# A change to a kernel

A Trainium2 kernel in Tile. Each change is traced through the code before it is run; then its result is given, and at the end why.

## The inputs

From the reference program:

~~~python
D_MODEL = 1024
BATCH = 1
SEQ = 256
DEPTH = 2
CONV_CH = D_MODEL // 2
CONV_WIDTH = 31
DIFF_QK_DIM = 64
DIFF_V_DIM = 2 * DIFF_QK_DIM
DIFF_HEADS = D_MODEL // 256
MOBA_HEAD_DIM = 64
MOBA_HEADS = D_MODEL // 128
MOBA_BLOCK = 256
MOBA_TOPK = 3
MOBA_Q_CHUNK = 32
ATTN_Q_BLOCK = 128
D_FF = 4 * D_MODEL
ROPE_THETA = 10000.0
N_BRANCHES = 3
LN_EPS = 1e-5
NEG = -1e30
DEEPNORM_ALPHA = (2.0 * DEPTH) ** 0.25
DEEPNORM_BETA = (8.0 * DEPTH) ** -0.25
COLS_CONV = 2 * CONV_CH
COLS_DIFF_QK = 2 * DIFF_HEADS * DIFF_QK_DIM
COLS_DIFF_V = DIFF_HEADS * DIFF_V_DIM
COLS_MOBA = MOBA_HEADS * MOBA_HEAD_DIM
COLS_GATE = N_BRANCHES * D_MODEL
IN_COLS = COLS_CONV + 2 * COLS_DIFF_QK + COLS_DIFF_V + 3 * COLS_MOBA + COLS_GATE
DEPTH_2 = 1
N_HEADS = 8
HEAD_DIM = 64
ATTN_WIDTH = N_HEADS * HEAD_DIM
KV_RANK = 128
IDX_HEADS = 8
IDX_DIM = 64
TOPK_MAX = 256
Q_BLOCK = 128
CHUNK = 128
GMLP_GROUPS = 4
GMLP_GROUP_DIM = 128
GMLP_WIDTH = GMLP_GROUPS * GMLP_GROUP_DIM
NUM_BUCKETS = 32
def setup_inputs(seed=0):
    out = dict(first_inputs(seed))
    for name, value in second_inputs(seed + 1).items():
        if name != "x":
            out[name + "_2"] = value
    return out
def setup_inputs(seed=0):
    import zlib
    import numpy as np
    out = dict(_drawn_inputs(seed))
    spreads = {}
    factors = {'b_gate': 5.037,
     'conv_b': 4.14,
     'conv_ln_g': 10.295,
     'conv_ln_b': 4.185,
     'lam_q1': 5.681,
     'lam_k1': 2.8,
     'lam_q2': 3.899,
     'lam_k2': 5.542,
     'diff_subln_g': 4.717,
     'b_ff1': 3.237,
     'kv_norm_g_2': 64.0,
     'ln_v_g_2': 162.52,
     'ln_v_b_2': 63.808,
     'b_spatial_2': 143.972,
     'norm1_g_2': 3.248,
     'norm2_g_2': 16.386,
     'router_group_b_2': 20.917,
     'router_expert_b_2': 50.815,
     'final_norm_g_2': 200.0,
     'rel_bias_2': 5.256}
    for name, (base, spread) in spreads.items():
        noise = np.random.default_rng([zlib.crc32(name.encode()), seed]).standard_normal(out[name].shape)
        drawn = base * np.exp(spread * noise) if base else spread * noise
        out[name] = __import__('jax').numpy.asarray(drawn.astype(out[name].dtype))
    for name, factor in factors.items():
        out[name] = (out[name] * factor).astype(out[name].dtype)
    return out
~~~

## The kernel

This version passes the check below. Parts that the changes do not touch are left out, as marked.

~~~python
import math
from contextlib import ExitStack
import numpy as np
import concourse.bass as bass
import concourse.tile as tile
from concourse import mybir
from concourse._compat import with_exitstack
F32 = mybir.dt.float32
F32R = mybir.dt.float32r
BF16 = mybir.dt.bfloat16
I32 = mybir.dt.int32
U32 = mybir.dt.uint32
AF = mybir.ActivationFunctionType
OP = mybir.AluOpType
AX = mybir.AxisListType.X
PSUM = bass.MemoryType.PSUM
T = 256
D = 1024
DEPTH = 2
NEG = -1e30
ALPHA = (2.0 * DEPTH) ** 0.25
CAP = 64
NE = 32
def _tm(w):
    k, n = w.shape
    kk = 2048 // n
    return [w[i * kk * 128:(i + 1) * kk * 128].reshape(kk, 128, n).transpose(1, 0, 2).reshape(128, 2048)
            for i in range(k // (128 * kk))]
def _fm(w):
    k, n = w.shape
    nk = k // 128
# ... lines 32 to 100 left out
def _colpack(p, second):
    parts, off = [], 0
    def put(name, a):
        nonlocal off
        full = np.zeros((128, a.shape[1]), np.float32)
# ... lines 106 to 130 left out
def _rowpack(p):
# ... lines 132 to 150 left out
    put("rb", np.concatenate([p["router_group_b_2"][0], np.full(4, -3e38, np.float32), p["router_expert_b_2"][0]]))
# ... lines 152 to 157 left out
def _constpack():
    parts, off = [], 0
    def put(name, a):
        nonlocal off
        full = np.zeros((128, a.shape[1]), np.float32)
        full[:a.shape[0]] = a
        parts.append(full)
# ... lines 165 to 182 left out
def _pack(inputs):
# ... lines 184 to 186 left out
    return {
# ... lines 188 to 194 left out
        "xt": x.reshape(2, 128, D).transpose(1, 0, 2).reshape(128, 2048),
# ... lines 196 to 198 left out
def net_kernel(ctx: ExitStack, tc: tile.TileContext, ws, wgu, wdn, cols, cols2, rows, cons, xt, xf, out, dbg=None):
    nc = tc.nc
    V, S, G, PE, SP = nc.vector, nc.scalar, nc.gpsimd, nc.tensor, nc.sync
    dbg = dbg or (lambda name, ap: None)
    cp = ctx.enter_context(tc.tile_pool(name="cp", bufs=1))
    wrp = ctx.enter_context(tc.tile_pool(name="wrp", bufs=3))
    sp = ctx.enter_context(tc.tile_pool(name="sp", bufs=2))
    wsp = ctx.enter_context(tc.tile_pool(name="wsp", bufs=6))
    up = ctx.enter_context(tc.tile_pool(name="up", bufs=16))
    pp = ctx.enter_context(tc.tile_pool(name="pp", bufs=2, space=PSUM))
    def U(name, dt=F32):
        return up.tile([128, 1024], dt, tag="u", name=name)
    def B(name, tag, dt=F32):
        return pp.tile([128, 512], dt, tag="tm" if tag == "tm" else "w", name=name, bufs=4)
    def sm(name, n, dt=F32, bufs=None):
        size, nb = next(c for c in ((96, 16), (384, 8), (512, 6)) if n <= c[0])
        t = sp.tile([128, size], dt, tag=f"s{size}", name=name, bufs=nb)
        return t[:, :n]
# ... lines 217 to 228 left out
    G.memset(wt, 0.0)
    oneb = cp.tile([128, 128], BF16, name="oneb")
    V.memset(oneb, 1.0)
    def warm(n):
        ps = B("warm", "w")
        for _ in range(n):
            PE.matmul(ps[:, 0:128], oneb, oneb, start=True, stop=True)
    warm(48)
# ... lines 237 to 247 left out
    ident = con("id", 128)
# ... lines 249 to 253 left out
    def row(name, tile_ap=None):
        o, n = _ROWS[name]
        t = U("row") if tile_ap is None else tile_ap
        SP.dma_start(t[:, :n], bass.AP(tensor=rows.tensor, offset=rows.offset + o, ap=[[0, 128], [1, n]]))
        return t[:, :n]
    def rstd(var, eps, n, scale=None):
        a = sm("rs_a", 16)
        if scale is None:
            V.tensor_scalar(a[:, :n], var, eps, None, op0=OP.add)
        else:
            V.tensor_scalar(a[:, :n], var, scale, eps, op0=OP.mult, op1=OP.add)
        r = sm("rs_r", 16, bufs=4)
        G.tensor_tensor(r[:, :n], a[:, :n], expo[:, :n], op=OP.pow)
        return r[:, :n]
    def rstd_rows(ss, eps):
        r = sm("rs_r", 16)
        G.tensor_tensor(r[:, 1:2], ss, epsd[:, 0:1] if eps == 1e-5 else epsd[:, 1:2], op=OP.add)
        G.tensor_tensor(r[:, 0:1], r[:, 1:2], expo[:, 0:1], op=OP.pow)
        return r[:, 0:1]
    def row32(name):
        r = row(name)
        S.activation(r, r, AF.Copy, scale=32.0)
# ... lines 276 to 278 left out
    ND = len(sources)
    qmap = [(u, r) for u in range(ND) for r in range(sources[u][1])]
    raws, quarts, last_low = {}, {}, []
    LA = 2
    NU0, NU1 = 5, 4
    def load(u):
        if u < ND and u not in raws:
            n = sources[u][1]
            t = wrp.tile([128, 4096], F32, tag="raw", name="raw")
            if u > 1:
                SP.dma_start(t[:, :n * 1024], sources[u][0])
            else:
                for r in range(n):
                    if u == 0 and r % 2 == 0:
                        SP.dma_start(X0[r // 2], xf[:, r * 512:(r + 2) * 512])
                    SP.dma_start(t[:, r * 1024:(r + 1) * 1024], sources[u][0][:, r * 1024:(r + 1) * 1024])
            if u == 1:
                SP.dma_start(ct, cons[:, :192])
                SP.dma_start(ct2, cons[:, 192:CW])
                SP.dma_start(pt, cols)
            raws[u] = t
# ... lines 300 to 307 stand in the diff
        raw = raws[u][:, r * 1024:(r + 1) * 1024]
# ... lines 309 to 328 stand in the diff
        xsrc += [wdn[p][:, r * 1024:(r + 1) * 1024] for r in range(4)]
    ring = ["u"] * NU0 + ["b"] * NB + ["r"] * 12 + ["wh", "wl"] * 6 + ["u"] * NU1
    xq = []
    def ahead_x(n):
        while len(xq) < min(n, len(xsrc)):
            i = len(xq)
            j = i % len(ring)
            if ring[j] == "r":
                j -= NU0 + NB
                if j % 4 == 0:
                    state["raw"] = wrp.tile([128, 4096], F32, tag="raw", name="rawx")
                t = state["raw"][:, (j % 4) * 1024:(j % 4 + 1) * 1024]
# ... lines 341 to 347 left out
            xq.append(t)
    def split2(h, l, src, scale=None):
        if scale is None:
            S.activation(h, src, AF.Copy)
            V.tensor_tensor(l, src, h.bitcast(F32), op=OP.subtract)
        else:
            S.activation(h, src, AF.Copy, scale=scale)
            V.scalar_tensor_tensor(l, src, scale, h.bitcast(F32), op0=OP.mult, op1=OP.subtract)
    class FM:
        def __init__(self, n, name):
            self.H = [U(name + "h", F32R) for _ in range(n)]
            self.L = [U(name + "l", F32R) for _ in range(n)]
        def h(self, k):
            return self.H[k // 4][:, (k % 4) * 256:(k % 4 + 1) * 256]
        def l(self, k):
            return self.L[k // 4][:, (k % 4) * 256:(k % 4 + 1) * 256]
    def mm3(o, lh, ll, rh, rl, first, last):
        PE.matmul(o, lh, rh, start=first, stop=False)
        PE.matmul(o, lh, rl, start=False, stop=False)
        PE.matmul(o, ll, rh, start=False, stop=last)
    def dense_fm(x, nt, nk, done, side=None):
        per = 1024 // (nk * 128)
        bank = None
        for q in range(nt // per):
            wh, wl = quarter()
            for j in range(per):
                n = q * per + j
                if n % 2 == 0:
                    bank = B("fm", "fm")
                o = bank[:, (n % 2) * 256:(n % 2 + 1) * 256]
                for k in range(nk):
                    c = (j * nk + k) * 128
                    mm3(o, wh[:, c:c + 128], wl[:, c:c + 128], x.h(k), x.l(k), k == 0, k == nk - 1)
                if n % 2 == 1 or n == nt - 1:
# ... lines 382 to 409 stand in the diff
                if side and k in (3, 5):
                    side()
            done(banks[0], 0)
# ... lines 413 to 437 stand in the diff
                q2.append(quarter())
                for t in range(2):
# ... lines 440 to 447 stand in the diff
            if k < nk - hold:
                for t in range(2):
                    tm_tile(x, banks[t], t, k0 + k, w[0], w[1], first and k == 0, False)
            else:
                qs.append((k, w))
                tm_tile(x, banks[0], 0, k0 + k, w[0], w[1], first and k == 0, k == nk - 1)
        if done:
            done(0)
# ... lines 456 to 496 stand in the diff
        q = [qr[64 * j:64 * j + 64, c] for j in range(2)]
        k = [kr[64 * j:64 * j + 64, c] for j in range(2)]
        mask = mneg3 if sel is None else sel
        for t, kc, masked in ((0, slice(0, 128), True), (1, slice(0, 256), True)) if sel is not None else (
                (0, slice(0, 128), True), (1, slice(0, 128), False), (1, slice(128, 256), True)):
            o = slice(t * 128 + kc.start, t * 128 + kc.stop)
            for j in range(2):
                PE.matmul(ps[j][:, o], q[j][:, t * 128:(t + 1) * 128], k[j][:, kc], start=True, stop=not masked)
            for j in range(2):
# ... lines 506 to 508 left out
    def softmax(src, sums):
        nm = sm("nm", 2, bufs=4)
        V.tensor_reduce(nm[:, 0:1], src[:, 0:128], AX, OP.max, negate=True)
        V.tensor_reduce(nm[:, 1:2], src[:, 128:384], AX, OP.max, negate=True)
        p = sm("pexp", 384, bufs=4)
        S.activation(p[:, 0:128], src[:, 0:128], AF.Exp, bias=nm[:, 0:1], accum_out=sums[:, 0:1])
        S.activation(p[:, 128:384], src[:, 128:384], AF.Exp, bias=nm[:, 1:2], accum_out=sums[:, 1:2])
        return p
    def probs_t(a):
        ps = B("pt", "at")
        PE.transpose(ps[:, 0:128], a[:, 0:128], ident)
        PE.transpose(ps[:, 128:256], a[:, 128:256], ident)
        PE.transpose(ps[:, 256:384], a[:, 256:384], ident)
        at = sm("aT", 384)
        S.activation(at, ps[:, 0:384], AF.Copy)
        return at
    def pv_fm(o, at, v, i):
        v = [[v[:, t * 512 + (2 * i + j) * 64:t * 512 + (2 * i + j + 1) * 64] for t in range(2)] for j in range(2)]
        for oc, t, ac in ((slice(0, 128), 0, slice(0, 128)), (slice(128, 256), 0, slice(128, 256)),
                          (slice(128, 256), 1, slice(256, 384))):
            for j in range(2):
                PE.matmul(o[64 * j:64 * j + 64, oc], v[j][t], at[j][:, ac],
                          start=t == 0, stop=oc.start == 0 or t == 1)
    cosn, sinn = con("cos", 256), con("sin", 256)
    def rope_done(dst, scale):
        rr = {}
        def f(bank, i):
# ... lines 536 to 546 left out
            G.tensor_tensor(r[:, 0:256], t1[:, 0:256], t2[:, 256:512], op=OP.subtract)
            G.tensor_tensor(r[:, 256:512], t1[:, 256:512], t2[:, 0:256], op=OP.add)
# ... lines 549 to 558 left out
    def step(jobs):
        if jobs:
            try:
                next(jobs[0])
            except StopIteration:
                jobs.pop(0)
    def pump_attn(n=1):
        for _ in range(n):
            step(attn_jobs)
    def pump(n=1):
        for _ in range(n):
# ... lines 570 to 572 left out
    RATES = dict(dq=(0, 2), dk=(3, 0), mq=(0, 4), mk=(2, 2), g1=(2, 4), yb=(2, 4), g2=(2, 4),
                 yc=(0, 4), g0=(2, 4), qi=(4, 0), q=(5, 0), u=(5, 0), gb=(4, 0), pb=(4, 0), ga=(4, 0))
    due = [0, 0]
    def pace(name):
        def f():
            for i, jobs in enumerate((side_jobs, attn_jobs)):
# ... lines 579 to 583 left out
    def two(*jobs):
        jobs = list(jobs)
        while jobs:
            for j in list(jobs):
                try:
                    next(j)
                except StopIteration:
                    jobs.remove(j)
                yield
# ... lines 593 to 599 left out
    tabd = tc.dram_tile([8, 128, 256], F32, name="tabd")
    def prepare():
        V.tensor_copy(identb, ident)
# ... lines 603 to 606 left out
        G.memset(expo, -0.5)
        G.memset(epsd[:, 0:1], 1e-5 * D)
        G.memset(epsd[:, 1:2], 1e-6 * D)
# ... lines 610 to 614 left out
        for l in range(DEPTH):
            lr = sm("lamr", 256)
            row(f"lam{l}", lr)
# ... lines 618 to 625 left out
            V.tensor_tensor(lam[:, l:l + 1], le[:, 0:1], le[:, 1:2], op=OP.subtract)
            V.tensor_scalar(sgc[:, l:l + 1], col(f"sg{l}"), 1.0 - li, None, op0=OP.mult)
        G.memset(hpad[:, :, 0:30], 0.0)
    arena, used = cp.tile([128, 704], F32, name="arena"), [0]
    vec = arena[:, 0:384]
    def biases():
        buck = sm("buck", 384)
        SP.dma_start(buck, cons[:, CW:])
        psb = B("vec", "at")
        PE.matmul(psb[0:8, 0:384], col("rel", 0, 8)[0:32], buck[0:32], start=True, stop=True)
        V.tensor_copy(vec[0:8], psb[0:8, 0:384])
    def bands():
        for part, m0 in enumerate((255, 127)):
            o = vec[0:8, 0:384]
            src = bass.AP(tensor=o.tensor, offset=o.offset + m0, ap=[o.ap[0], [-1, 128], [1, 128]])
            SP.dma_start(tabd[:, :, part * 128:(part + 1) * 128], src)
    R = [None, None]
    X = FM(2, "x")
    ahead(1)
    for h in range(2):
        V.tensor_copy(X.H[h], X0[h])
        V.tensor_tensor(X.L[h], X0[h], X.H[h].bitcast(F32), op=OP.subtract)
        split(2 * h)
        split(2 * h + 1)
    late = None
    for l in range(DEPTH):
# ... lines 652 to 658 left out
        dense_v(x, take_v(vd), late=late, n2=512, done2=take_v(vm))
# ... lines 660 to 666 left out
        def diff_job(part, l=l, dq=dq, dk=dk, vd=vd, yb=yb, obd=obd):
            for h in range(part, 4, 2):
                ps = scores(dq, dk, h)
                yield
                sums = sm("dsum", 4)
# ... lines 672 to 677 left out
                for t, c in ((0, slice(0, 128)), (1, slice(128, 384))):
                    S.activation(p[1][:, c], p[1][:, c], AF.Copy, scale=rc[:, 2 + t:3 + t])
                    V.scalar_tensor_tensor(a[:, c], p[0][:, c], rc[:, t:t + 1], p[1][:, c],
                                           op0=OP.mult, op1=OP.subtract)
                yield
                at = probs_t(a)
                yield
                if h % 2 == 0:
                    obd[h // 2] = B("dpv", "at")
# ... lines 687 to 690 left out
                PE.matmul(o[:, 0:128], at[:, 0:128], v0, start=True, stop=True)
                PE.matmul(o[:, 128:256], at[:, 128:256], v0, start=True, stop=False)
                PE.matmul(o[:, 128:256], at[:, 256:384], v1, start=False, stop=True)
                yield
                if h % 2 == 0:
                    continue
                c2 = slice((h // 2) * 512, (h // 2 + 1) * 512)
                osb, on, ss = sm("osb", 512), sm("on", 512), sm("oss", 4)
                S.activation(osb, ob, AF.Copy)
                for a in range(4):
                    c = slice(a * 128, (a + 1) * 128)
                    S.activation(on[:, c], osb[:, c], AF.Square, accum_out=ss[:, a:a + 1])
                r = rstd(ss, 1e-5, 4, scale=1.0 / 128)
                yield
                for a in range(4):
                    c = slice(a * 128, (a + 1) * 128)
                    S.activation(on[:, c], osb[:, c], AF.Copy, scale=r[:, a:a + 1])
                yield
                ps = B("ot", "at")
                for a in range(4):
                    PE.transpose(ps[:, a * 128:(a + 1) * 128], on[:, a * 128:(a + 1) * 128], ident)
                split2(yb.H[0][:, c2], yb.L[0][:, c2], ps, scale=sgc[:, l:l + 1])
                yield
        asb = U("asb")
        def take_a(bank, i):
            S.activation(asb[:, i * 512:(i + 1) * 512], bank, AF.Copy, scale=0.5)
# ... lines 717 to 724 left out
        def conv_job(l=l, ya=ya):
            acc = U("cacc")
            for c in range(4):
                o = acc[:, c * 256:(c + 1) * 256]
                V.tensor_scalar(o, hpad[:, c, 0:256], col(f"cw{l}", c * 31), col(f"cb{l}", c), op0=OP.mult, op1=OP.add)
                for j in range(1, 31):
                    V.scalar_tensor_tensor(o, hpad[:, c, j:j + 256], col(f"cw{l}", c * 31 + j), o,
                                           op0=OP.mult, op1=OP.add)
                    if j % 4 == 0:
                        yield
            cn = U("cn")
            for t in range(2):
                ps = B("ct", "at")
                for c in range(4):
                    PE.transpose(ps[:, c * 128:(c + 1) * 128],
                                 acc[:, c * 256 + t * 128:c * 256 + (t + 1) * 128], ident)
# ... lines 741 to 745 left out
                V.tensor_scalar(cn[:, t * 512:(t + 1) * 512], ps, mv[:, 0:1], r, op0=OP.subtract, op1=OP.mult)
                yield
            for hp in range(2):
                ps = B("cb", "at")
                for c2 in range(2):
                    for t in range(2):
                        c = hp * 2 + c2
                        PE.transpose(ps[:, c2 * 256 + t * 128:c2 * 256 + (t + 1) * 128],
                                     cn[:, t * 512 + c * 128:t * 512 + (c + 1) * 128], ident)
                th = sm("cth", 512)
                z = sm("cz", 512)
                for c2 in range(2):
                    c = hp * 2 + c2
                    s = slice(c2 * 256, (c2 + 1) * 256)
# ... lines 760 to 763 left out
                s = slice(hp * 512, (hp + 1) * 512)
                split2(ya.H[0][:, s], ya.L[0][:, s], z)
                yield
        side_jobs.append(conv_job())
        dense_fm(x, 4, 8, rope_done(dq, 0.125), pace("dq"))
        dense_fm(x, 4, 8, rope_done(dk, 1.0), pace("dk"))
        attn_jobs.append(two(diff_job(0), diff_job(1)))
# ... lines 771 to 774 left out
        def moba_job(part, mq=mq, mk=mk, vm=vm, yc=yc, obm=obm):
            for i in range(part, 4, 2):
                ps = scores(mq, mk, i)
                yield
                p = []
                for j in range(2):
                    sums, rc = sm("msum", 2), sm("mrec", 2)
                    p.append(softmax(ps[j], sums))
                    V.reciprocal(rc, sums)
                    for t, c in ((0, slice(0, 128)), (1, slice(128, 384))):
                        S.activation(p[j][:, c], p[j][:, c], AF.Copy, scale=rc[:, t:t + 1])
                    yield
                at = []
                for j in range(2):
                    at.append(probs_t(p[j]))
                    yield
                if i % 2 == 0:
                    obm[i // 2] = B("mpv", "at")
                ob = obm[i // 2]
                pv_fm(ob[:, (i % 2) * 256:(i % 2 + 1) * 256], at, vm, i)
                if i % 2 == 1:
                    s = slice((i // 2) * 512, (i // 2 + 1) * 512)
                    split2(yc.H[0][:, s], yc.L[0][:, s], ob)
                yield
        attn_jobs.append(two(moba_job(0), moba_job(1)))
        m = [U("m"), U("m")]
        M = None
        for bi, (br, y) in enumerate(((1, yb), (2, yc), (0, ya))):
            gt = [U("gt"), U("gt")]
            def take_gate(bank, i, gt=gt, br=br):
                for a in range(2):
                    n = 2 * i + a
                    S.activation(gt[n // 4][:, (n % 4) * 256:(n % 4 + 1) * 256], bank[:, a * 256:(a + 1) * 256],
                                 AF.Tanh, scale=0.5, bias=bgh[:, l * 24 + br * 8 + n:l * 24 + br * 8 + n + 1])
            dense_fm(x, 8, 8, take_gate, pace(("g1", "g2", "g0")[bi]))
# ... lines 810 to 812 left out
            else:
                drain()
                M = FM(2, "M")
            def take_y(bank, i, gt=gt, bi=bi):
# ... lines 817 to 823 left out
                if bi == 2:
                    s = slice((i % 2) * 512, (i % 2 + 1) * 512)
                    split2(M.H[i // 2][:, s], M.L[i // 2][:, s], d, scale=0.5)
            dense_fm(y, 8, 4, take_y, pace(("yb", "yc", "yc")[bi]))
        banks = [[B("acc", "tm") for _ in range(2)] for _ in range(2)]
        if l == 0:
            R = [U("r"), U("r")]
            for t in range(2):
                SP.dma_start(R[t], xt[:, t * 1024:(t + 1) * 1024])
# ... lines 833 to 853 stand in the diff
        for i in range(9):
            if i < 8:
                nh = FM(1, "hid")
                def take_h(bank, j, nh=nh, i=i):
                    r = sm("hr", 512)
                    for a in range(2):
                        n = i * 4 + 2 * j + a
                        S.activation(r[:, a * 256:(a + 1) * 256], bank[:, a * 256:(a + 1) * 256], AF.Relu,
                                     bias=col(f"bf1{l}", n))
                    V.tensor_tensor(r, r, r, op=OP.mult)
                    s = slice(j * 512, (j + 1) * 512)
                    split2(nh.H[0][:, s], nh.L[0][:, s], r)
                if i == 0:
                    pre = U("pre")
                    def take_pre(bank, t, pre=pre):
                        S.activation(pre[:, t * 512:(t + 1) * 512], bank, AF.Copy)
                    dense_v(X, take_pre, tags="w", late=late)
                    for j in range(2):
                        bank = B("pt", "w")
                        for a in range(2):
                            for t in range(2):
                                c = t * 512 + (2 * j + a) * 128
                                PE.transpose(bank[:, a * 256 + t * 128:a * 256 + (t + 1) * 128], pre[:, c:c + 128], ident)
                        take_h(bank, j)
                else:
                    dense_fm(X, 4, 8, take_h)
# ... lines 880 to 883 left out
            if i and i < 8:
                dense_rows(hid, banks, 0, 4, i == 1)
            if i < 8:
                hid = nh
        last = l == DEPTH - 1
        if last:
            par2.extend([U("p2a"), U("p2b")])
            SP.dma_start(par2[0], cols2[:, 0:1024])
            SP.dma_start(par2[1][:, :cols2.shape[1] - 1024], cols2[:, 1024:])
# ... lines 893 to 920 stand in the diff
        S.activation(b, src, AF.Copy)
        S.activation(a, src, AF.Square)
        V.tensor_scalar(a, a, 0.044715, 1.0, op0=OP.mult, op1=OP.add)
# ... lines 924 to 930 stand in the diff
    def norm_v(t):
        v = sm("gv", 512)
        gelu2(v, vn[:, t * 512:(t + 1) * 512], 512)
        st = sm("cst", 6)
        V.bn_stats(st, v)
        mv = sm("cmv", 2)
        V.bn_aggr(mv, st)
        r = rstd(mv[:, 1:2], 1e-6, 1, scale=0.25)
        rh = sm("rh", 1)
        V.tensor_scalar(rh, r, 0.5, None, op0=OP.mult)
        V.tensor_scalar(v, v, mv[:, 0:1], rh, op0=OP.subtract, op1=OP.mult)
        G.tensor_tensor(v, v, lvg, op=OP.mult)
        G.tensor_tensor(vn[:, t * 512:(t + 1) * 512], v, lvb, op=OP.add)
    ckt = U("ckt")
    cks, kit, kif, cTT = (ckt[:, i * 256:(i + 1) * 256] for i in range(4))
    witm = cp.tile([128, 16], F32, name="witm")
    Kh, v2 = U("Kh"), U("v2")
    ckss = sm("ckss", 2)
    def take_ck(bank, t):
        c = slice(t * 128, (t + 1) * 128)
        S.activation(cks[:, c], bank[:, 0:128], AF.Copy)
        S.activation(sm("cksq", 128), bank[:, 0:128], AF.Square, accum_out=ckss[:, t:t + 1])
        V.tensor_copy(kit[:, c].rearrange("p (a d) -> p a d", a=2),
# ... lines 954 to 959 stand in the diff
            c = slice(t * 128, (t + 1) * 128)
            S.activation(cks[:, c], cks[:, c], AF.Copy, scale=r[:, t:t + 1])
        yield
        yield
        ps = B("ck", "at")
        for t in range(2):
            c = slice(t * 128, (t + 1) * 128)
            PE.transpose(ps[:, t * 128:(t + 1) * 128], cks[:, c], ident)
            PE.transpose(ps[:, 256 + t * 128:256 + (t + 1) * 128], kit[:, c], ident)
        S.activation(cTT, ps[:, 0:256], AF.Copy, scale=col("kvg"))
        S.activation(kif, ps[:, 256:512], AF.Copy)
        yield
        yield
        for hp in range(2):
            ps = B("kh", "at")
            for a in range(2):
                PE.matmul(ps[:, a * 256:(a + 1) * 256], col("wuk", (hp * 2 + a) * 128, 128), cTT, start=True, stop=True)
            S.activation(Kh[:, hp * 512:(hp + 1) * 512], ps, AF.Copy)
            yield
        for t in range(2):
            ps = B("v2", "at")
            PE.matmul(ps, cTT[:, t * 128:(t + 1) * 128], col("wuv", 0, 512), start=True, stop=True)
            S.activation(v2[:, t * 512:(t + 1) * 512], ps, AF.Copy)
            yield
        G.tensor_tensor(wsm[:, 0:512].rearrange("p (g i) -> p g i", g=4),
                        col("wsp", 0, 512).rearrange("p (g i) -> p g i", g=4),
                        con("tril", 128)[:, None, :].to_broadcast([128, 4, 128]), op=OP.mult)
        for t in range(2):
            norm_v(t)
            yield
    side_jobs.append(ckv_job())
    qif, qf = U("qif"), U("qf")
    selm = Y(192).bitcast(BF16)
    def take_to(dst, scale=1.0):
        def f(bank, i):
            S.activation(dst[:, i * 512:(i + 1) * 512], bank, AF.Copy, scale=scale)
        return f
    dense_fm(x, 4, 8, take_to(qif), pace("qi"))
    def index_job():
        acc = U("iacc")[:, :384]
        for i in range(4):
            ps = [B("ix", "tm"), B("ix", "tm")]
# ... lines 1002 to 1007 left out
            for j in range(2):
# ... lines 1009 to 1011 left out
                for t, cc in ((0, slice(0, 128)), (1, slice(128, 384))):
# ... lines 1013 to 1017 left out
                yield
        V.tensor_tensor(acc[:, 0:128], acc[:, 0:128], con("mneg", 128), op=OP.add)
        V.tensor_tensor(acc[:, 256:384], acc[:, 256:384], con("mneg", 128), op=OP.add)
        for r in range(8):
            for cc in (slice(0, 128), slice(128, 384)):
# ... lines 1023 to 1025 left out
            yield
        V.tensor_scalar(acc, acc, -2e38, NEG, op0=OP.is_gt, op1=OP.mult)
        V.tensor_tensor(selm, acc, mneg3, op=OP.add)
        yield
    side_jobs.append(index_job())
# ... lines 1031 to 1036 left out
    def gmlp_job():
        for gp in range(2):
            ps = B("sp", "at")
            for a in range(2):
                g = gp * 2 + a
                for t in range(2):
                    PE.matmul(ps[:, a * 256 + t * 128:a * 256 + (t + 1) * 128],
                              vn[:, t * 512 + g * 128:t * 512 + (g + 1) * 128], wsm[:, g * 128:(g + 1) * 128],
                              start=True, stop=True)
            v = sm("gv", 512)
            V.tensor_tensor(v.rearrange("p (g t i) -> p g t i", g=2, t=2), ps.rearrange("p (g t i) -> p g t i", g=2, t=2),
                            bsr[:, gp * 256:(gp + 1) * 256].rearrange("p (g i) -> p g i", g=2)[:, :, None, :]
                            .to_broadcast([128, 2, 2, 128]), op=OP.add)
            s = slice(gp * 512, (gp + 1) * 512)
            V.tensor_tensor(v, v, uf[:, s], op=OP.mult)
            split2(yb2.H[0][:, s], yb2.L[0][:, s], v, scale=0.5)
            yield
    ob2 = {}
    def attn2_job(part0):
        for i in range(part0, 4, 2):
            ps = scores(qf, Kh, i, selm)
            s = [sm("s2", 384), sm("s2", 384)]
            for j in range(2):
                for part in range(3):
                    cc = slice(part * 128, (part + 1) * 128)
                    V.tensor_tensor(s[j][:, cc], ps[j][:, cc], bandv[part][:, 2 * i + j, :], op=OP.add)
            yield
            p = []
            for j in range(2):
                sums, rc = sm("msum", 2), sm("mrec", 2)
                p.append(softmax(s[j], sums))
                V.reciprocal(rc, sums)
                for t, cc in ((0, slice(0, 128)), (1, slice(128, 384))):
                    S.activation(p[j][:, cc], p[j][:, cc], AF.Copy, scale=rc[:, t:t + 1])
                yield
            at = []
            for j in range(2):
                at.append(probs_t(p[j]))
                yield
            if i % 2 == 0:
                ob2[i // 2] = B("mpv", "at")
            ob = ob2[i // 2]
            pv_fm(ob[:, (i % 2) * 256:(i % 2 + 1) * 256], at, v2, i)
            if i % 2 == 1:
                sl = slice((i // 2) * 512, (i // 2 + 1) * 512)
                split2(ya2.H[0][:, sl], ya2.L[0][:, sl], ob)
            yield
    side_jobs.insert(0, gmlp_job())
    side_jobs.append(two(attn2_job(0), attn2_job(1)))
    m = [U("m"), U("m")]
    for bi, y in enumerate((yb2, ya2)):
# ... lines 1088 to 1091 left out
        if bi == 1:
            drain()
            M = FM(2, "M")
            ahead_x(NU0 + NB)
        def take_y2(bank, i, gt=gt, bi=bi):
# ... lines 1097 to 1100 left out
            else:
                V.scalar_tensor_tensor(g, g, 1.0, bank, op0=OP.add, op1=OP.mult)
                V.tensor_tensor(d, d, g, op=OP.add)
                s = slice((i % 2) * 512, (i % 2 + 1) * 512)
                split2(M.H[i // 2][:, s], M.L[i // 2][:, s], d, scale=0.5)
        dense_fm(y, 8, 4, take_y2, pace("pb") if bi == 0 else None)
    banks = [[B("acc", "tm") for _ in range(2)] for _ in range(2)]
    n2r = row32("n2g")
    hF = [U("hF"), U("hF")]
    hm = [[sm("hm", 512) for _ in range(2)] for _ in range(2)]
    yb4 = [[None, None], [None, None]]
    psl, psn = B("lg", "at"), B("pos", "at")
    rbr = row("rb", sm("rbr", 40))
# ... lines 1114 to 1128 left out
    def route(t):
# ... lines 1130 to 1138 left out
        o2 = tiny("o2", 32)
        V.tensor_scalar(o2, con("iota", 32), ex[:, 1:2], None, op0=OP.is_equal)
        V.scalar_tensor_tensor(selb[:, t], con("iota", 32), ex[:, 0:1], o2, op0=OP.is_equal, op1=OP.add)
        PE.matmul(psn[:, t * 32:(t + 1) * 32], trib, selb[:, t], start=True, stop=t == 0)
        if t:
            PE.matmul(psn[:, 32:64], oneb, selb[:, 0], start=False, stop=True)
            PE.matmul(psn[:, 64:96], oneb, selb[:, 0], start=True, stop=False)
            PE.matmul(psn[:, 64:96], oneb, selb[:, 1], start=False, stop=True)
        V.scalar_tensor_tensor(posm[:, t], psn[:, t * 32:(t + 1) * 32], 1.0, selb[:, t], op0=OP.add, op1=OP.mult)
        parts[t] = (lg, gm, me, em)
    def rms2(t):
# ... lines 1150 to 1156 stand in the diff
            c = slice(h * 512, (h + 1) * 512)
            V.scalar_tensor_tensor(hm[t][h], r2[:, c], rs, n2r[:, c], op0=OP.mult, op1=OP.mult)
# ... lines 1159 to 1165 stand in the diff
                      start=k == 0, stop=k == 7)
        route(t)
        one_hot(sr0, 0, t)
    def one_hot(sr, g, t):
        V.tensor_tensor(sr[:, t * 256:(t + 1) * 256].rearrange("p (e s) -> p e s", e=4),
                        con("iota", 64)[:, None, :].to_broadcast([128, 4, 64]),
                        posm[:, t, g * 4:(g + 1) * 4][:, :, None].to_broadcast([128, 4, 64]), op=OP.is_equal)
    sr0 = sm("sr", 512, F32R)
    dense_rows(M, banks, 0, 8, True, rms2)
    cov = cp.tile([128, 64], F32, name="cov").rearrange("p (t c) -> p t c", t=2)
    cmi = cp.tile([128, 1], I32, name="cmi")
    cparts = cp.tile([128, 2, 3, 32], BF16, name="cparts")
    def weights():
        for t in range(2):
            lg, gm, me, em = parts[t]
            nm, gs, e, ge = tiny("nm", 2), tiny("gs", 2), tiny("e", 32), tiny("ge", 4)
            V.tensor_scalar(nm[:, 0:1], gm[:, 0:1], -1.0, None, op0=OP.mult)
            V.tensor_scalar(nm[:, 1:2], em[:, 0:1], -1.0, None, op0=OP.mult)
            S.activation(ge, lg[:, 0:4], AF.Exp, bias=nm[:, 0:1], accum_out=gs[:, 0:1])
            S.activation(e, me, AF.Exp, bias=nm[:, 1:2])
            V.scalar_tensor_tensor(e, e, 1.0, selb[:, t], op0=OP.mult, op1=OP.mult, accum_out=gs[:, 1:2])
# ... lines 1187 to 1190 left out
        V.scalar_tensor_tensor(cov, pos, float(CAP), comb, op0=OP.is_ge, op1=OP.mult)
        V.tensor_reduce(nm[:, 0:1], psn[:, 64:96], AX, OP.max)
        V.tensor_copy(cmi, nm[:, 0:1])
        ch = two_tiles("ch")
        V.tensor_scalar(ch, comb, 0.5, None, op0=OP.mult)
        for i in range(3):
            V.tensor_copy(cparts[:, :, i, :], ch)
            if i < 2:
                V.tensor_tensor(ch, ch, cparts[:, :, i, :], op=OP.subtract)
    hH = [U("hH", F32R), U("hH", F32R)]
    hL = [U("hL", F32R), U("hL", F32R)]
    for t in range(2):
        for h in range(2):
            s = slice(h * 512, (h + 1) * 512)
            split2(hH[t][:, s], hL[t][:, s], hm[t][h])
    def gather(g):
# ... lines 1207 to 1214 left out
        G.tensor_copy(sb, sr.bitcast(F32))
        xg = XG
        for k2 in range(4):
            ps = B("ga", "at")
            for kk in range(2):
                c = slice((k2 * 2 + kk) * 128, (k2 * 2 + kk + 1) * 128)
                o = ps[:, kk * 256:(kk + 1) * 256]
# ... lines 1222 to 1227 left out
            else:
                S.activation(dst, ps, AF.Copy)
            yield
        pc = B("cs", "at")
# ... lines 1232 to 1240 left out
        pst = B("pst", "at", BF16)
# ... lines 1242 to 1246 left out
        S.activation(st, pst, AF.Copy)
# ... lines 1248 to 1251 left out
    def gate_up(p):
        xg, cs, st = G_[p // 2]
        p2 = p % 2
        ps = B("gu", "fm")
# ... lines 1256 to 1270 left out
    def turn(p):
        th = HF[p]
        ps = B("ht", "at")
        for c in range(2):
            PE.transpose(ps[:, c * 128:(c + 1) * 128], th[:, c * 128:(c + 1) * 128], ident)
        hf = sm("hf", 256)
        S.activation(hf, ps[:, 0:256], AF.Copy)
        HF[p] = hf
    def down(p):
        hf, st = HF.pop(p), G_[p // 2][2]
        o2 = []
        for half in range(2):
            ps = B("dn", "fm")
# ... lines 1284 to 1289 left out
            split2(oh, ol, ps)
            o2.append((oh, ol))
        for half in range(2):
            for t in range(2):
                lh = st[:, (p % 2) * 256 + t * 128:(p % 2) * 256 + (t + 1) * 128]
                for i in range(2):
                    PE.matmul(yb4[t][half], lh, o2[half][i], start=False, stop=i == 1 and p == NP - 1)
    side_jobs.append(gather(0))
# ... lines 1298 to 1300 left out
    for p in range(NP):
        if p % 2 == 1 and p + 1 < NP:
            side_jobs.append(gather(p // 2 + 1))
# ... lines 1304 to 1311 left out
    with tc.If(rv >= CAP + 1):
        pso = B("cvt", "at")
        for t in range(2):
            PE.transpose(pso[0:32, t * 128:(t + 1) * 128], cov[:, t, :], ident)
        cvt = sm("cvt", 256)
        V.tensor_copy(cvt[0:32], pso[0:32, 0:256])
        hF = [U("hF"), U("hF")]
# ... lines 1319 to 1330 left out
            wd = wrp.tile([128, 4096], F32, tag="raw", name="wdo")
            SP.dma_start(wd, wdn[bass.ds(i, 1)].rearrange("o p c -> p (o c)"))
            for a in range(2):
                w = wrp.tile([128, 4096], F32, tag="raw", name="wgo")
# ... lines 1335 to 1359 left out
    for t in range(2):
        ss = sm("fss", 3)
# ... lines 1362 to 1370 left out
def kernel(**inputs):
# ... lines 1372 to 1376 left out
    for name, a in packed.items():
        a = np.ascontiguousarray(a)
        arrays[f"in_{name}"] = a
        args.append(nc.dram_tensor(f"in_{name}", a.shape, mybir.dt.from_np(a.dtype), kind="ExternalInput").ap())
    args.append(nc.dram_tensor("out_0", (1, T, D), F32, kind="ExternalOutput").ap())
# ... lines 1382 to 1385 left out
~~~

## The check

Each version is built for the chip and then run in the instruction-level simulator with its race detector on. The run must end, and the outputs must be finite and agree with the reference within bounds. A version can fail by a data race, a semaphore race, a deadlock, NaN or inf, wrong values, a read of memory that it has not written, or a refusal by the build. The simulator fills memory that was never written with NaN and refuses most reads of bytes that still belong to an earlier tile. Tile gives a tile its slot at its first write; tiles of one tag take their slots in the order in which the code first writes them, while other ready work may be reordered; a deadlock over slots is found when the kernel is built.

## Change 1, to the kernel above

~~~diff
--- before.py
+++ after.py
@@ -300,8 +300,8 @@
     def ahead(u):
         for i in range(u + 1):
             load(i)
-    def split(q):
-        if q in quarts or q >= len(qmap):
+    def split_h(q):
+        if q in quarts or q < state["q"] or q >= len(qmap):
             return
         u, r = qmap[q]
         ahead(u)
@@ -309,20 +309,28 @@
         wh = wsp.tile([128, 1024], F32R, tag="wh", name="wh")
         wl = wsp.tile([128, 1024], F32R, tag="wl", name="wl")
         S.activation(wh, raw, AF.Copy)
+        quarts[q] = [wh, wl, raw]
+    def split_l(q):
+        if q not in quarts or quarts[q][2] is None:
+            return
+        wh, wl, raw = quarts[q]
+        quarts[q][2] = None
         i = V.tensor_tensor(wl, raw, wh.bitcast(F32), op=OP.subtract)
         if q == 3:
             last_low.append(i)
-        quarts[q] = (wh, wl)
+    def split(q):
+        split_h(q)
+        split_l(q)
     state = {"q": 0}
-    def quarter():
+    def quarter(la=LA):
         q = state["q"]
-        state["q"] += 1
         ahead(qmap[q][0] + 2)
         if qmap[q][0] + 2 >= ND:
             ahead_x(NU0 + NB + 4 * (qmap[q][0] + 3 - ND))
-        for i in range(LA + 1):
+        for i in range(la + 1):
             split(q + i)
-        return quarts.pop(q)
+        state["q"] += 1
+        return quarts.pop(q)[:2]
     xsrc = []
     for p in range(NE // 2):
         xsrc += [wgu[2 * p + a][:, r * 1024:(r + 1) * 1024] for r in range(4) for a in range(2)]
@@ -382,28 +390,35 @@
                     done(bank, n // 2)
             if side:
                 side()
-    def tm_tile(x, banks, t, k, wh, wl, first, last):
+    def tm_tile(x, banks, t, k, wh, wl, first, last, j0=0):
         s = slice(t * 128, (t + 1) * 128)
-        for j, b in enumerate(banks):
+        for j, b in enumerate(banks, j0):
             c = slice(j * 512, (j + 1) * 512)
             PE.matmul(b, x.h(k)[:, s], wh[:, c], start=first, stop=False)
             PE.matmul(b, x.h(k)[:, s], wl[:, c], start=False, stop=False)
             PE.matmul(b, x.l(k)[:, s], wh[:, c], start=False, stop=last)
     def dense_v(x, done, side=None, tags="tm", late=None, n2=0, done2=None):
         banks = [B("tm", tags), B("tm", tags)]
-        qs = [quarter() for _ in range(4)]
-        def go(t, ks, which, first, last, o=None, qs=qs, per=2):
+        def go(t, ks, which, first, last, o=None, q2=None, per=2):
             s = slice(t * 128, (t + 1) * 128)
             n = 1024 // per
             for i, k in enumerate(ks):
                 c = slice((k % per) * n, (k % per + 1) * n)
                 for j, (xl, wl) in enumerate(which):
-                    PE.matmul(banks[t] if o is None else o, (x.l(k) if xl else x.h(k))[:, s], qs[k // per][wl][:, c],
+                    PE.matmul(banks[t] if o is None else o, (x.l(k) if xl else x.h(k))[:, s],
+                              (qs if q2 is None else q2)[k // per][wl][:, c],
                               start=first and i + j == 0,
                               stop=last and i == len(ks) - 1 and j == len(which) - 1)
         lo, hi = range(4), range(4, 8)
         every = [(0, 0), (0, 1), (1, 0)]
+        per = 1024 // n2 if n2 else 0
+        def second():
+            o2 = [B("tm2", tags)[:, :n2] for _ in range(2)]
+            q2 = [quarter()]
+            go(0, range(per), every, True, False, o2[0], q2, per)
+            return o2, q2
         if late is None:
+            qs = [quarter() for _ in range(4)]
             for k in range(8):
                 for t in range(2):
                     go(t, [k], every, k == 0, k == 7)
@@ -413,25 +428,43 @@
             done(banks[1], 1)
             if side:
                 side()
+            if n2:
+                o2, q2 = second()
         else:
+            g0, g1, long, region = late
+            q0 = state["q"]
+            ahead(qmap[q0][0] + 2)
+            for i in range(4):
+                split_h(q0 + i)
+            next(g1), next(g1)
+            if long:
+                next(g1)
+            next(g0), next(g0)
+            if not long:
+                next(g1)
+            next(g0, None)
+            qs = [quarts[q0 + i] for i in range(4)]
             go(0, range(8), [(0, 0)], True, False)
             go(0, range(8), [(1, 0)], False, False)
-        if n2:
-            per = 1024 // n2
-            o2 = [B("tm2", tags)[:, :n2] for _ in range(2)]
-            q2 = [quarter()]
-            go(0, range(per), every, True, False, o2[0], q2, per)
-        if late is not None:
-            late()
+            next(g1), next(g1)
+            for i in range(4):
+                split_l(q0 + i)
+                quarts.pop(q0 + i)
+            state["q"] += 4
+            if long:
+                o2, q2 = second()
+            next(g1), next(g1)
             go(0, range(8), [(0, 1)], False, True)
+            done(banks[0], 0)
+            next(g1, None)
             go(1, lo, [(0, 0), (0, 1)], True, False)
-            done(banks[0], 0)
             go(1, lo, [(1, 0)], False, False)
             go(1, hi, [(0, 0), (0, 1)], False, False)
             go(1, hi, [(1, 0)], False, True)
             done(banks[1], 1)
-            if side:
-                side()
+            region.__exit__(None, None, None)
+            if n2 and not long:
+                o2, q2 = second()
         if n2:
             go(1, range(per), every, True, False, o2[1], q2, per)
             for q in range(1, 8 // per):
@@ -440,8 +473,8 @@
                     go(t, range(q * per, (q + 1) * per), every, False, q == 8 // per - 1, o2[t], q2, per)
             for t in range(2):
                 done2(o2[t], t)
-    def dense_rows(x, banks, k0, nk, first, done=None):
-        hold = 4 if done else 0
+    def dense_rows(x, banks, k0, nk, first, done=None, gen=None, long=False):
+        hold = 4 if done or gen else 0
         qs = []
         for k in range(nk):
             w = quarter()
@@ -456,41 +489,66 @@
             for k, w in qs:
                 tm_tile(x, banks[1], 1, k0 + k, w[0], w[1], first and k == 0, k == nk - 1)
             return done(1)
-    def norm_rows(z, eps, sums, g, b):
-        ss = sm("nss", 1)
-        dump = U("dump")
+        if gen:
+            region = tc.manual_schedule()
+            region.__enter__()
+            g0, g1 = gen(0), gen(1)
+            for _ in range(5):
+                next(g0)
+            for j, b in enumerate(banks[1]):
+                for k, w in qs:
+                    tm_tile(x, [b], 1, k0 + k, w[0], w[1], first and k == 0, k == nk - 1, j)
+            return g0, g1, long, region
+    def norm_steps(t, R, banks, X, g, b, keep, n1r=None):
+        halves = (slice(0, 512), slice(512, 1024))
+        z, zs = U("z"), sm("zs", 2)
+        for h in range(2):
+            V.scalar_tensor_tensor(z[:, halves[h]], R[t][:, halves[h]], ALPHA, banks[t][h], op0=OP.mult, op1=OP.add,
+                                   accum_out=zs[:, h:h + 1])
+            yield
+        nm, ss = sm("nnm", 1), sm("nss", 2)
+        V.tensor_scalar(nm, zs[:, 0:1], zs[:, 1:2], -1.0 / D, op0=OP.add, op1=OP.mult)
+        S.activation(sm("dump", 512).bitcast(BF16), z, AF.Square, bias=nm, accum_out=ss[:, 0:1])
         y = U("xn")
-        halves = (slice(0, 512), slice(512, 1024))
-        if sums is None:
-            S.activation(dump, z, AF.Square, accum_out=ss)
-            r = rstd_rows(ss, eps)
+        V.scalar_tensor_tensor(y, z, nm, g, op0=OP.add, op1=OP.mult)
+        r = rstd_rows(ss[:, 0:1], 1e-5)
+        yield
+        for c in halves:
+            V.scalar_tensor_tensor(y[:, c], y[:, c], r, b[:, c], op0=OP.mult, op1=OP.add)
+        yield
+        xn = y
+        if n1r is not None:
+            S.activation(sm("dump", 512).bitcast(BF16), y, AF.Square, accum_out=ss[:, 1:2])
+            r = rstd_rows(ss[:, 1:2], 1e-6)
+        yield
+        if n1r is not None:
+            xn = U("xn")
             for c in halves:
-                V.scalar_tensor_tensor(y[:, c], z[:, c], r, g[:, c], op0=OP.mult, op1=OP.mult)
-        else:
-            nm = sm("nnm", 1)
-            V.tensor_scalar(nm, sums[:, 0:1], sums[:, 1:2], -1.0 / D, op0=OP.add, op1=OP.mult)
-            S.activation(dump, z, AF.Square, bias=nm, accum_out=ss)
-            V.scalar_tensor_tensor(y, z, nm, g, op0=OP.add, op1=OP.mult)
-            r = rstd_rows(ss, eps)
-            for c in halves:
-                V.scalar_tensor_tensor(y[:, c], y[:, c], r, b[:, c], op0=OP.mult, op1=OP.add)
-        return y
-    def to_fm(xn, t, x, full=None):
+                V.scalar_tensor_tensor(xn[:, c], y[:, c], r, n1r[:, c], op0=OP.mult, op1=OP.mult)
+        yield
+        at = lambda a: a.rearrange("p (k t) -> p k t", k=4)[:, :, t * 128:(t + 1) * 128]
+        p3 = []
         for h in range(2):
             ps = B("tr", "at")
             for kk in range(4):
-                k = 4 * h + kk
-                src = xn[:, k * 128:(k + 1) * 128] if full is None else xn[h][:, kk * 128:(kk + 1) * 128]
-                PE.transpose(ps[:, kk * 128:(kk + 1) * 128], src, ident)
+                PE.transpose(ps[:, kk * 128:(kk + 1) * 128], xn[:, (4 * h + kk) * 128:(4 * h + kk + 1) * 128], ident)
+            p3.append(ps.rearrange("p (k t) -> p k t", k=4))
+            S.activation(at(X.H[h]), p3[h], AF.Copy)
+        yield
+        for h in range(2):
+            V.tensor_tensor(at(X.L[h]), p3[h], at(X.H[h]).bitcast(F32), op=OP.subtract)
+        keep(t, y)
+    def to_fm(xn, t, full):
+        for h in range(2):
+            ps = B("tr", "at")
+            for kk in range(4):
+                PE.transpose(ps[:, kk * 128:(kk + 1) * 128], xn[h][:, kk * 128:(kk + 1) * 128], ident)
             p3 = ps.rearrange("p (k t) -> p k t", k=4)
             at = lambda a: a.rearrange("p (k t) -> p k t", k=4)[:, :, t * 128:(t + 1) * 128]
-            if full is not None:
-                if h:
-                    V.tensor_copy(at(full[h]), p3)
-                else:
-                    S.activation(at(full[h]), p3, AF.Copy)
+            if h:
+                V.tensor_copy(at(full[h]), p3)
             else:
-                split2(at(x.H[h]), at(x.L[h]), p3)
+                S.activation(at(full[h]), p3, AF.Copy)
     def scores(qr, kr, i, sel=None):
         ps = [B("sc", "tm"), B("sc", "tm")]
         c = slice(i * 256, (i + 1) * 256)
@@ -833,21 +891,10 @@
         X = FM(2, "x")
         g1, b1, bf = row32(f"l1g{l}"), row(f"l1b{l}"), row(f"bf2{l}")
         V.tensor_scalar(bf, bf, 1.0 / ALPHA, None, op0=OP.mult)
-        def ln1(t, banks=banks, X=X, R=R, g1=g1, b1=b1, bf=bf):
-            z, zs = U("z"), sm("zs", 2)
-            for h in range(2):
-                c = slice(h * 512, (h + 1) * 512)
-                V.scalar_tensor_tensor(z[:, c], R[t][:, c], ALPHA, banks[t][h],
-                                       op0=OP.mult, op1=OP.add, accum_out=zs[:, h:h + 1])
-            xn = norm_rows(z, 1e-5, zs, g1, b1)
-            def rest():
-                to_fm(xn, t, X)
-                R[t] = U("r")
-                G.tensor_tensor(R[t], xn, bf, op=OP.add)
-            if t:
-                return rest
-            rest()
-        late = dense_rows(M, banks, 0, 8, True, ln1)
+        def keep1(t, y, R=R, bf=bf):
+            R[t] = U("r")
+            G.tensor_tensor(R[t], y, bf, op=OP.add)
+        late = dense_rows(M, banks, 0, 8, True, gen=lambda t: norm_steps(t, R, banks, X, g1, b1, keep1))
         dbg(f"r1_{l}", R)
         banks = [[B("acc", "tm") for _ in range(2)] for _ in range(2)]
         hid = None
@@ -893,28 +940,12 @@
         X = FM(2, "x")
         g2, b2 = row32(f"l2g{l}"), row(f"l2b{l}")
         n1r = row32("n1g") if last else None
-        def ln2(t, banks=banks, X=X, R=R, g2=g2, b2=b2, n1r=n1r):
-            z, zs = U("z"), sm("zs", 2)
-            for h in range(2):
-                c = slice(h * 512, (h + 1) * 512)
-                V.scalar_tensor_tensor(z[:, c], R[t][:, c], ALPHA, banks[t][h], op0=OP.mult, op1=OP.add,
-                                       accum_out=zs[:, h:h + 1])
-            R[t] = norm_rows(z, 1e-5, zs, g2, b2)
-            xn = R[t] if n1r is None else norm_rows(R[t], 1e-6, None, n1r, None)
-            if t:
-                return lambda: to_fm(xn, t, X)
-            if n1r is not None:
-                warm(24)
-            to_fm(xn, t, X)
-        late = dense_rows(hid, banks, 0, 4, False, ln2)
+        def keep2(t, y, R=R):
+            R[t] = y
+        late = dense_rows(hid, banks, 0, 4, False, gen=lambda t: norm_steps(t, R, banks, X, g2, b2, keep2, n1r),
+                          long=last)
         dbg(f"r2_{l}", R)
     x = X
-    wsm = U("wsm")
-    band = [U("band") for _ in range(2)]
-    bandv = [b.rearrange("p (h c) -> p h c", c=128) for b in band]
-    for part in range(2):
-        S.dma_start(bandv[part], tabd[:, :, part * 128:(part + 1) * 128].rearrange("h p c -> p h c"))
-    bandv.append(bandv[0])
     def gelu2(dst, src, n):
         a = sm("ge1", 512)[:, :n]
         b = sm("ge2", 512)[:, :n]
@@ -924,7 +955,6 @@
         V.tensor_tensor(a, a, b, op=OP.mult)
         S.activation(a, a, AF.Tanh, scale=math.sqrt(2.0 / math.pi))
         V.scalar_tensor_tensor(dst, a, 1.0, b, op0=OP.add, op1=OP.mult)
-    lvg, lvb, bsr = row("lvg"), row("lvb"), row("bs")
     vn = U("vn")
     def take_gv(bank, t):
         S.activation(vn[:, t * 512:(t + 1) * 512], bank, AF.Copy)
@@ -954,6 +984,13 @@
                       bank[:, 128:192][:, None, :].to_broadcast([128, 2, 64]))
         V.tensor_scalar(witm[:, t * 8:(t + 1) * 8], bank[:, 192:200], (8 ** -0.5) * (64 ** -0.5), None, op0=OP.mult)
     dense_v(x, take_gv, late=late, n2=256, done2=take_ck)
+    lvg, lvb, bsr = row("lvg"), row("lvb"), row("bs")
+    wsm = U("wsm")
+    band = [U("band") for _ in range(2)]
+    bandv = [b.rearrange("p (h c) -> p h c", c=128) for b in band]
+    for part in range(2):
+        S.dma_start(bandv[part], tabd[:, :, part * 128:(part + 1) * 128].rearrange("h p c -> p h c"))
+    bandv.append(bandv[0])
     def ckv_job():
         r = rstd(ckss, 1e-6, 2, scale=1.0 / 128)
         for t in range(2):
@@ -1150,7 +1187,7 @@
         r2 = U("r")
         for h in range(2):
             V.tensor_tensor(r2[:, h * 512:(h + 1) * 512], banks[t][h], R[t][:, h * 512:(h + 1) * 512], op=OP.add)
-        ss, dump = sm("nss", 1), U("dump")
+        ss, dump = sm("nss", 1), sm("dump", 512).bitcast(BF16)
         S.activation(dump, r2, AF.Square, accum_out=ss)
         rs = rstd_rows(ss, 1e-6)
         for h in range(2):
@@ -1159,7 +1196,7 @@
         for h in range(2):
             yb4[t][h] = B("yacc", "tm")
             PE.matmul(yb4[t][h], ident, r2[:, h * 512:(h + 1) * 512], start=True, stop=False)
-        to_fm(hm[t], t, None, full=hF)
+        to_fm(hm[t], t, hF)
         for k in range(8):
             PE.matmul(psl[:, t * 40:(t + 1) * 40],
                       hF[k // 4][:, (k % 4) * 256 + t * 128:(k % 4) * 256 + (t + 1) * 128], col("rw", k * 40, 40),
~~~

### Trace

1. Hunks in order.
- `split` becomes `split_h` (ACT writes `wh`) and `split_l` (DVE writes `wl`). `quarts` holds `[wh, wl, raw]`, and `quarter(la=LA)` advances `state["q"]` at its end.
- `tm_tile` gains `j0`.
- `dense_v` is recut: `go` takes `q2`, `second()` is new, and the late branch steps two generators inside a region.
- `dense_rows` gains `gen`, opens `tc.manual_schedule()` and returns `(g0, g1, long, region)`.
- `norm_rows` becomes `norm_steps`. `to_fm` keeps only its `full` form. `dump` moves from tag `u` to `s512` as bf16.
- `ln1` and `ln2` become `keep1` and `keep2`, with `long=last` on the second.
- The `wsm`, `band` and `lvg/lvb/bsr` loads move below the last late `dense_v`. `rms2` changes `dump` and its `to_fm` call.

2. Do the generator steps match the `next` calls? Yields of `norm_steps`: 1 and 2 after the two z halves; 3 after `y` and the first rstd; 4 after the bias; 5 after the second square; 6 after the optional `xn`; 7 after the transposes and `X.H`. Then `X.L`, `keep` and the end. `dense_rows` takes g0 to 5. With long, `dense_v` takes g1 to 3, g0 to 7, and `next(g0, None)` ends g0. Later pairs take g1 to 5 and to 7, and `next(g1, None)` ends it before `go(1, lo, ...)`. Without long the counts are the same. X's t=0 columns are written before `go(0, ...)` and its t=1 columns before `go(1, ...)`.

3. Are the names bound? The lambda over `banks`, `X`, `R`, `g1`, `b1` is called inside `dense_rows`, before `banks` is rebound, and generator arguments bind at that call. `R[t]` is replaced only in `keep`, after z has read it. `qs` is assigned in both branches before `go` uses it, and `state` exists before the first `split`. `quarter()` returns a two-element list, so `wh, wl = quarter()` works.

4. Is `dump` legal? 512 fp32 words viewed as BF16 give 1024 elements, the width of z, `y` and `r2`. The destination is SBUF, and the sums go to `ss` in fp32. No objection.

5. PSUM, tag "tm" (4 slots). `acc` fills all four. g0 steps 1 and 2 free the pair of t=0, and g1 steps 1 and 2 free the other. The long path then first-writes `banks[0]`, `o2[0]`, `banks[1]`, `o2[1]`: four. For `tags="w"`, g0's two `tr`, `banks[0]`, g1's two `tr` and `banks[1]` peak at four, since g0's `tr` end at its `X.L` writes. Each engine that touches these banks is ordered by Tile's dependencies.

6. Accumulation. `tm_tile(x, [b], 1, ..., j)` uses `enumerate(banks, j0)`, so the weight columns follow j. For t=0 the products are (0,0) with start, (1,0), then (0,1) with stop, into one bank. The Trainium skill's rule for a shared bank × quadrant (only one group may clear bits at a time) is kept, since `o2[0]` is another tile.

7. Do the deferred `wl` writes precede their reads? Quarters q0 and q0+1 come fully split from the earlier lookahead. `split_l(q0 + i)` writes the low parts of q0+2 and q0+3 before `go(0, range(8), [(0, 1)], ...)`. The raw slot is safe: the load of u0+3 is requested only in `second()`, after those subtractions.

8. The `wh`/`wl` slots: `wsp` has `bufs=6`. At the end of `dense_rows`, four quarters are held and two are prefetched: six. The t=1 matmuls are emitted before `dense_v`, so they release the held four, and `split_h(q0+2)` and `split_h(q0+3)` get slots. Live: q0 to q0+3, four.

9. In the non-long case, `second()` comes after `region.__exit__`, behind every `go(1, ...)`, so the four quarters can be freed. Closed by `if n2 and not long`.

10. Long case, with `n2=256`: `state["q"] += 4`, then `second()` calls `quarter()`. Its `la` is 2; no printed call passes another value, and unchanged code knew no such argument. The loop does `split(q0+4)`, `split(q0+5)`, `split(q0+6)`. The first two take slots five and six. Does q0+6 get a seventh? The take_gv product has four 1024-wide quarters and take_ck two, so q0+6 belongs to the next product, `qi`, and exists.

11. Who releases a slot for q0+6? q0's `wh` is still needed by `go(1, lo, ...)` and q0+4's by both `o2` groups. q0's `wl` is needed by `go(0, ..., [(0, 1)])` and again by `go(1, lo, ...)`. The earliest release of a `wh` is therefore inside `go(1, lo, [(1, 0)])`.

12. What does `go(1, lo, ...)` need? `X.H` for t=1, written by `S.activation(at(X.H[h]), p3[h], AF.Copy)` in g1 step 7. That stands after `second()` in the code, on ACT, the same engine as `S.activation(wh, raw, AF.Copy)` for q0+6. On DVE, the `wl` subtraction of q0+6 likewise stands before g1's step 6 (`xn`, on which the transposes depend) and the `X.L` writes.

13. Is that order binding? The old code reached seven quarters too: four `quarter()` calls left q0 to q0+5 live, and the n2 quarter asked for q0+6 before `late()`. There Tile could let the split wait and issue `late()`'s ready work first. The changed code is inside `tc.manual_schedule()`, entered in `dense_rows` and left only after `go(1, hi, ...)`. The call's name, and the hand-interleaved steps within, indicate that code order is kept. Under code order, ACT waits at split q0+6 for a slot that only a later PE matmul frees, and that matmul waits for a later ACT write: a cycle.

14. Remaining places. `lvg`, `lvb`, `bsr`, `wsm` and `bandv` are read only in jobs that run after the moved lines. In the long region, tag `u` holds R, hid, X, three rows, `par2` and the z/y/xn tiles, about 15 of 16 at most by the printed lines, with z and old R freed along the way. `to_fm(hm[t], t, hF)` matches its new signature.

15. Weighing. Values, banks and bindings hold. The one fault is the seventh `wh`/`wl` tile requested inside the fixed-order region in the last layer's norm. If the region keeps code order, it is a certain slot deadlock found when the kernel is built; only a region that still reorders would let the version pass. The forecast is a deadlock.

Verdict before the run: it deadlocks (chance of passing: 27 in 100).

### Result

The version deadlocked.

~~~text
DeadlockException: Deadlock detected!
Tile wh_9247 (needed by I-9249, InstActivation from kernel.py::311) is waiting for a slot of tag 'wh' (without tag= or offset=, a tile's tag is its name) of pool 'wsp' (bufs=6); all of that tag's slots are held by wh_9096, wh_9106, wh_9173, wh_9176, wh_9239, wh_9243.
Tile raw_9523 (needed by I-9524, InstDMACopy from kernel.py::289) is waiting for a slot of tag 'raw' (without tag= or offset=, a tile's tag is its name) of pool 'wrp' (bufs=3); all of that tag's slots are held by raw_9171, raw_9237, raw_9378.
If the tiles on a line above must be live at the same time, raise bufs= for their tag or give some of them another tag.
  line 1419, in kernel: with tile.TileContext(nc) as tc:
~~~

## Trying a fix

Steps 10 to 13 found this. wh_9247, requested at line 311, is the seventh wh for bufs=6: the split of q0+6 asked for by the long path's second(). The six listed holders fit q0 to q0+5. raw_9523 follows, as unsplit quarters keep a raw slot.

~~~diff
--- before.py
+++ after.py
@@ -415,5 +415,5 @@
         def second():
             o2 = [B("tm2", tags)[:, :n2] for _ in range(2)]
-            q2 = [quarter()]
+            q2 = [quarter(1)]
             go(0, range(per), every, True, False, o2[0], q2, per)
             return o2, q2
~~~

With la=1, second() splits only q0+4 and q0+5, so the fixed-order region peaks at six wh and six wl. Quarter q0+6 is requested by the next quarter(), after region.__exit__ and after all go(1, ...) matmuls that release q0 to q0+3. The other callers merely split q0+6 later. The raw wait should vanish with it. A second slot cycle in the region, hidden so far, remains possible: tag u has few spare slots and some lines are left out. Chance of passing: 84 in 100.

The patched version passed the check.

The run confirms that six slots suffice once the request for q0+6 leaves the region, and no hidden cycle appeared; the patched version was not run on a chip. The patch cures the fault. It gives up one quarter of prefetch at every `second()`, including the calls with `late is None` and without `long`, which stand outside the region.

## Why change 1 failed

The rule that decides the case is that a tile waits until one of its tag's `bufs` slots is free; the message states it. Before the change, the same seventh request stood before `late()` but outside any region, so Tile could issue `late()`'s ready work while the split waited. Inside `tc.manual_schedule()` the printed order evidently holds, and that way out is gone.

On a chip. The build stops while the instructions are being ordered, so no program exists and nothing reaches a chip.

The trace in hindsight. The forecast of a deadlock was right, and steps 10 to 13 decided it. Step 13's reading that the region keeps code order rested on the name of the call; the deadlock, and the pass once the request moved out of the region, bear it out. Step 14's total of about 15 of 16 `u` tiles and step 7's raw timing rested partly on left-out lines; the patched version, which keeps those tiles and loads, passed, so they fit there. No second fault showed.

To carry over. When work is moved into a region that fixes issue order, recount each tag's live tiles including prefetched ones at every request, and check that the reads which free a slot do not depend on work that the fixed order holds behind that request.
